# A change to a kernel

A Trainium2 kernel in Tile. Each change is traced through the code before it is run; then its result is given, and at the end why.

## The inputs

From the reference program:

~~~python
D_MODEL = 1024
BATCH = 1
SEQ = 2048
DEPTH = 1
N_META = 16
D_MIX = D_MODEL
D_CONV = D_MIX // 2
CONV_HEADS = 8
CONV_WIDTH = 3
D_RET = D_MIX - D_CONV
RET_HEADS = 4
RET_HEAD_DIM = D_RET // RET_HEADS
CHUNK = 128
ROPE_BASE = 10000.0
EPS = 1e-6
N_PROJ = 8
kernel_name = "hymba_conv_retention_hybrid"
_drawn_inputs = setup_inputs
def setup_inputs(seed: int = 0) -> dict:
    key = jax.random.key(seed)
    ks = jax.random.split(key, 8)
    x = jax.random.normal(ks[0], (BATCH, SEQ, D_MODEL), jnp.float32)
    meta = jax.random.normal(ks[1], (N_META, D_MODEL), jnp.float32)
    norm1_g = 1.0 + 0.02 * jax.random.normal(ks[2], (D_MODEL,), jnp.float32)
    w_in = jax.random.normal(ks[3], (D_MODEL, N_PROJ * D_CONV), jnp.float32) * D_MODEL ** -0.5
    conv_w = jax.random.normal(ks[4], (CONV_WIDTH, D_CONV), jnp.float32) * CONV_WIDTH ** -0.5
    ret_norm_g = 1.0 + 0.02 * jax.random.normal(ks[5], (D_RET,), jnp.float32)
    w_out = jax.random.normal(ks[6], (D_MIX, D_MODEL), jnp.float32) * D_MIX ** -0.5
    final_g = 1.0 + 0.02 * jax.random.normal(ks[7], (D_MODEL,), jnp.float32)
    return {"x": x, "meta": meta, "norm1_g": norm1_g, "w_in": w_in, "conv_w": conv_w,
            "ret_norm_g": ret_norm_g, "w_out": w_out, "final_g": final_g}
def setup_inputs(seed=0):
    import zlib
    import numpy as np
    out = dict(_drawn_inputs(seed))
    spreads = {}
    factors = {'norm1_g': 2.678, 'ret_norm_g': 7.685, 'final_g': 2.863}
    for name, (base, spread) in spreads.items():
        noise = np.random.default_rng([zlib.crc32(name.encode()), seed]).standard_normal(out[name].shape)
        drawn = base * np.exp(spread * noise) if base else spread * noise
        out[name] = __import__('jax').numpy.asarray(drawn.astype(out[name].dtype))
    for name, factor in factors.items():
        out[name] = (out[name] * factor).astype(out[name].dtype)
    return out
~~~

## The kernel

This version passes the check below. Lines that stand in the diff are not repeated here, as marked.

~~~python
from contextlib import ExitStack
import concourse.bass as bass
import concourse.tile as tile
from concourse import mybir
from concourse._compat import with_exitstack
from concourse.masks import make_identity
F32 = mybir.dt.float32
F32R = mybir.dt.float32r
BF16 = mybir.dt.bfloat16
# ... lines 10 to 27 stand in the diff
    freqs = (1.0 / (10000.0 ** (np.arange(half) / half))).astype(np.float32)
    pos = np.arange(NMETA + SEQ, dtype=np.float32)
    ang = (freqs[:, None] * pos[None, :]).astype(np.float64)
    cos, sin = np.cos(ang), np.sin(ang)
    rot = np.stack([np.concatenate([cos, cos], 0), np.concatenate([sin, -sin], 0)], 1)
    lg = np.log(np.float32(1.0) - np.float32(2.0) ** (-5.0 - np.arange(NG, dtype=np.float32)))
    lg = lg.astype(np.float32).astype(np.float64)
    i = np.arange(P, dtype=np.float64)
    causal = (i[None, :] >= i[:, None]).astype(np.float64)
    mask = np.stack([causal * np.exp(-(P + i[:, None] + 1) * g) for g in lg], 1)
    kd = np.stack([np.exp(-(i + 1) * g) for g in lg], 1)
    kd_meta = np.zeros((P, NG))
    kd_meta[:NMETA] = kd[P - NMETA :]
    row = np.stack([np.exp((P + i + 1) * g) * P**-0.5 for g in lg], 1)
    cols = np.concatenate([kd, kd_meta, row, row * row], 1)
    chunk_decay = [float(np.exp(P * g)) for g in lg]
    return {
        "rot": rot.astype(np.float32),
        "mask": mask.astype(np.float32),
        "cols": cols.astype(np.float32),
    }, chunk_decay
@with_exitstack
def hybrid_trunk(ctx: ExitStack, tc: tile.TileContext, t, out: bass.AP, chunk_decay):
    nc = tc.nc
    x = t["x"]
# ... lines 53 to 80 stand in the diff
        nc.vector.tensor_scalar(
# ... lines 82 to 114 stand in the diff
            in1=col.rearrange("p (a c) -> p a c", c=1).broadcast_to([n, a, n]),
            op=ALU.mult,
        )
        rp = ps_misc()
        nc.tensor.matmul(
# ... lines 120 to 397 stand in the diff
    from concourse.bass_utils import run_bass_kernel_spmd
# ... lines 399 to 420 stand in the diff
    nc = bacc.Bacc("TRN2", target_bir_lowering=False, num_devices=1)
    ins, aps = {}, {}
    for name, a in arrays.items():
        a = np.ascontiguousarray(a)
        ins[f"in_{name}"] = a
        aps[name] = nc.dram_tensor(f"in_{name}", a.shape, mybir.dt.from_np(a.dtype), kind="ExternalInput").ap()
    out = nc.dram_tensor("out_y", (SEQ, D), F32, kind="ExternalOutput").ap()
    with tile.TileContext(nc, schedule_with_timeline_sim=True) as tc:
        hybrid_trunk(tc, aps, out, chunk_decay)
    r = run_bass_kernel_spmd(nc, [ins], core_ids=[0])
    return r.results[0]["out_y"].reshape(1, SEQ, D)
~~~

## The check

Each version is built for the chip and then run in the instruction-level simulator with its race detector on. The run must end, and the outputs must be finite and agree with the reference within bounds. A version can fail by a data race, a semaphore race, a deadlock, NaN or inf, wrong values, a read of memory that it has not written, or a refusal by the build. The simulator fills memory that was never written with NaN and refuses most reads of bytes that still belong to an earlier tile. Tile gives a tile its slot at its first write; tiles of one tag take their slots in the order in which the code first writes them, while other ready work may be reordered; a deadlock over slots is found when the kernel is built.

## Change 1, to the kernel above

~~~diff
--- before.py
+++ after.py
@@ -10,18 +10,19 @@
 AF = mybir.ActivationFunctionType
 ALU = mybir.AluOpType
 P = 128
-WB, WR, XR = 4, 2, 2
 D = 1024
 SEQ = 2048
 NMETA = 16
 KT = D // P
 NG = 4
 EPS = 1e-6
-BLK = 512
-NR = SEQ // BLK
-CH = BLK // P
-W0 = NMETA + BLK
+HB = 512
+NR = 2
+BLK = SEQ // NR
+CH = HB // P
+KH = KT // 2
 CX, CB, CC, CG, Q, K, V, RG = range(8)
+RING, RAW, SUMS, GEN, COPIES = 4, 6, 2, 16, 2
 def retention_constants():
     import numpy as np
     half = P // 2
@@ -53,28 +54,102 @@
     const = ctx.enter_context(tc.tile_pool(name="const", bufs=1))
     sb = ctx.enter_context(tc.tile_pool(name="sb", bufs=2))
     ps = ctx.enter_context(tc.tile_pool(name="ps", bufs=4, space=bass.MemoryType.PSUM))
+    dram = ctx.enter_context(tc.tile_pool(name="dram", bufs=1, space=bass.MemoryType.DRAM))
     def ps_proj():
-        return ps.tile([P, BLK], F32, name="pj", tag="pj", bufs=4)
+        return ps.tile([P, HB], F32, name="pj", tag="pj", bufs=4)
     def ps_misc():
-        return ps.tile([P, BLK], F32, name="ms", tag="ms", bufs=4)
+        return ps.tile([P, HB], F32, name="ms", tag="ms", bufs=4)
+    def gen(name="g"):
+        return sb.tile([P, 2 + HB], F32, name=name, tag="g", bufs=GEN)
     def split(hi, lo, src):
         nc.scalar.copy(out=hi, in_=src)
         nc.vector.tensor_tensor(out=lo, in0=src, in1=hi.bitcast(F32), op=ALU.subtract)
-    def weight_unit(src, a, pieces=1):
-        raw = sb.tile([P, a, KT * P // a], F32, name="w_raw", tag="w_raw", bufs=WR)
-        hi = sb.tile([P, a, KT * P // a], F32R, name="w_hi", tag="w_hi", bufs=WB)
-        lo = sb.tile([P, a, KT * P // a], F32R, name="w_lo", tag="w_lo", bufs=WB)
-        src = src.rearrange("p (a b) -> p a b", a=a)
-        n = a // pieces
-        for i in range(pieces):
-            s = slice(i * n, (i + 1) * n)
-            nc.sync.dma_start(raw[:, s], src[:, s])
-            split(hi[:, s], lo[:, s], raw[:, s])
-        return hi, lo
-    def square_sum(src, ss):
-        junk = sb.tile([P, D], BF16, name="junk", tag="junk", bufs=1)
-        n = src.shape[0]
-        nc.scalar.activation(junk[:n], src, AF.Square, accum_out=ss)
+    def add(eng, out, a, b):
+        eng.tensor_tensor(out=out, in0=a, in1=b, op=ALU.add)
+    def sub(eng, out, a, b):
+        eng.tensor_tensor(out=out, in0=a, in1=b, op=ALU.subtract)
+    def stationary(loads):
+        raw = []
+        for load in loads:
+            a = sb.tile([P, HB], F32, name="ra", tag="ra", bufs=RAW)
+            load(a)
+            raw.append(a)
+        a11, a12, a21, a22 = raw
+        def parts(src):
+            hi = sb.tile([P, HB], F32R, name="wh", tag="wh", bufs=RING)
+            lo = sb.tile([P, HB], F32R, name="wl", tag="wl", bufs=RING)
+            split(hi, lo, src)
+            return hi, lo
+        def total(op, a, b):
+            s = sb.tile([P, HB], F32, name="sa", tag="sa", bufs=SUMS)
+            op(nc.gpsimd, s, a, b)
+            return s
+        w = [parts(a11), parts(a12)]
+        s1 = total(add, a21, a22)
+        s2 = total(sub, s1, a11)
+        w += [parts(s2), parts(s1)]
+        w.append(parts(total(sub, a11, a21)))
+        w.append(parts(total(sub, a12, s2)))
+        w.append(parts(a22))
+        return w, raw
+    def moving(blocks):
+        m = [[] for _ in range(7)]
+        for kt in range(KH):
+            b11, b12, b21, b22 = blocks(kt)
+            def parts(i, src):
+                hi = sb.tile([P, HB], F32R, name=f"mh{i}{kt}", tag=f"mh{i}{kt}", bufs=1)
+                lo = sb.tile([P, HB], F32R, name=f"ml{i}{kt}", tag=f"ml{i}{kt}", bufs=1)
+                split(hi, lo, src)
+                m[i].append((hi, lo))
+            def total(eng, a, b):
+                s = sb.tile([P, HB], F32, name="sa", tag="sa", bufs=SUMS)
+                sub(eng, s, a, b)
+                return s
+            parts(0, b11)
+            parts(1, b21)
+            t1 = total(nc.gpsimd, b12, b11)
+            t2 = total(nc.vector, b22, t1)
+            parts(2, t2)
+            parts(3, t1)
+            parts(4, total(nc.gpsimd, b22, b12))
+            parts(5, b22)
+            parts(6, total(nc.vector, b21, t2))
+        return m
+    def quad(loads, m, take, extra=None):
+        w, raw = stationary(loads)
+        if extra:
+            extra(raw)
+        def product(i, bank, first):
+            (wh, wl) = w[i]
+            for kt in range(KH):
+                ks = slice(kt * P, (kt + 1) * P)
+                mh, ml = m[i][kt]
+                for n, (a, b) in enumerate(((wl, mh), (wh, ml), (wh, mh))):
+                    nc.tensor.matmul(
+                        bank, a[:, ks], b, start=first and kt == 0 and n == 0, stop=kt == KH - 1 and n == 2,
+                        skip_group_check=not first,
+                    )
+        def copy(bank):
+            c = sb.tile([P, HB], F32, name="tc", tag="tc", bufs=COPIES)
+            nc.scalar.copy(out=c, in_=bank)
+            return c
+        xb = ps_proj()
+        product(0, xb, True)
+        c = copy(xb)
+        yb = ps_proj()
+        product(1, yb, True)
+        take(0, 0, yb, c)
+        product(2, xb, False)
+        u2 = copy(xb)
+        zb = ps_proj()
+        product(3, zb, True)
+        c = copy(zb)
+        product(4, xb, False)
+        take(1, 1, xb, c)
+        product(5, zb, False)
+        take(0, 1, zb, u2)
+        product(6, xb, False)
+        take(1, 0, xb, None)
     def rsqrt_mean(r, total):
         n, w = total.shape
         v = sb.tile([P, CH], F32, name="rs_v", tag="rs_v", bufs=4)
@@ -82,33 +157,9 @@
             out=v[:n, :w], in0=total, scalar1=1.0 / D, scalar2=EPS, op0=ALU.mult, op1=ALU.add
         )
         nc.gpsimd.tensor_tensor(out=r, in0=v[:n, :w], in1=neg_half[:n, :w], op=ALU.pow)
-    gain = const.tile([P, KT], F32, name="gain")
-    nc.scalar.dma_start(gain, t["norm1_g"])
-    def load_raw(r):
-        src = t["xT0"] if r == 0 else t["xT"][r - 1]
-        w = W0 if r == 0 else BLK
-        rows = []
-        for k in range(0, KT, 2):
-            xr = sb.tile([P, 2, W0], F32, name="xr", tag="xr", bufs=XR)
-            for j in range(2) if r == 0 else [slice(0, 2)]:
-                eng = nc.scalar if r == 0 else nc.sync
-                eng.dma_start(xr[:, j, :w], src[:, k : k + 2, :][:, j, :])
-            rows += [xr[:, 0, :w], xr[:, 1, :w]]
-        return rows
-    def split_x(r, xr):
-        w = W0 if r == 0 else BLK
-        xh = sb.tile([P, KT, W0], F32R, name="xh", tag="xh", bufs=1)
-        xl = sb.tile([P, KT, W0], F32R, name="xl", tag="xl", bufs=1)
-        for k in range(KT):
-            nc.scalar.mul(xh[:, k, :w], xr[k], gain[:, k : k + 1])
-            nc.vector.scalar_tensor_tensor(
-                out=xl[:, k, :w], in0=xr[k], scalar=gain[:, k : k + 1], in1=xh[:, k, :w].bitcast(F32),
-                op0=ALU.mult, op1=ALU.subtract,
-            )
-        return xh, xl
     def spread(col, n, dst):
         a = col.shape[1]
-        diag = sb.tile([P, CH, P], F32, name="diag", tag="y")
+        diag = sb.tile([P, HB], F32, name="rot", tag="rot", bufs=1).rearrange("p (a c) -> p a c", a=CH)
         nc.vector.tensor_tensor(
             out=diag[:n, :a, :n],
             in0=ident[:n, :n].rearrange("p (a c) -> p a c", a=1).broadcast_to([n, a, n]),
@@ -120,278 +171,355 @@
             rp[:, : a * n].rearrange("p (a c) -> p a c", a=a), ones[:n, :], diag[:n, :a, :n], start=True, stop=True
         )
         nc.scalar.copy(out=dst, in_=rp[:, : a * n])
-    def row_factors(r):
-        nm = NMETA if r == 0 else 0
-        w = nm + BLK
-        rr = sb.tile([P, W0], F32, name="rr", tag="rr", bufs=1)
-        rr2 = sb.tile([P, W0], F32, name="rr2", tag="rr2", bufs=1)
-        ys = []
-        if nm:
-            mt = sb.tile([P, D], F32, name="yo", tag="yo", bufs=CH)
-            nc.sync.dma_start(mt[:nm], t["meta"])
-            ss = sb.tile([P, CH], F32, name="ss", tag="ss", bufs=4)
-            square_sum(mt[:nm], ss[:nm, 0:1])
-            rc = sb.tile([P, CH], F32, name="rc", tag="rc")
-            rsqrt_mean(rc[:nm, 0:1], ss[:nm, 0:1])
-            spread(rc[:nm, 0:1], nm, rr[:, :nm])
-        ss = sb.tile([P, CH], F32, name="ss", tag="ss", bufs=4)
-        for c in range(CH):
-            y = sb.tile([P, D], F32, name="yo", tag="yo", bufs=CH)
-            row = r * BLK + c * P
-            nc.sync.dma_start(y, x[row : row + P, :])
-            square_sum(y, ss[:, c : c + 1])
-            ys.append(y)
-        rc = sb.tile([P, CH], F32, name="rc", tag="rc")
-        rsqrt_mean(rc, ss)
-        spread(rc, P, rr[:, nm:w])
-        nc.gpsimd.tensor_tensor(out=rr2[:, :w], in0=rr[:, :w], in1=rr[:, :w], op=ALU.mult)
-        rot_k = sb.tile([P, 2, W0], F32, name="rot_k", tag="rot_k", bufs=1)
-        rot_q = sb.tile([P, 2, W0], F32, name="rot_q", tag="rot_q", bufs=1)
-        p0 = NMETA + r * BLK - nm
-        nc.sync.dma_start(rot_k[:, :, :w], t["rot"][:, :, p0 : p0 + w])
-        for a in range(2):
-            nc.gpsimd.tensor_tensor(out=rot_q[:, a, :w], in0=rot_k[:, a, :w], in1=rr[:, :w], op=ALU.mult)
-            nc.gpsimd.tensor_tensor(out=rot_k[:, a, :w], in0=rot_q[:, a, :w], in1=rr[:, :w], op=ALU.mult)
-        return ys, rr, rr2, rot_k, rot_q
-    def project(section, g, xh, xl, blocks):
-        wh, wl = weight_unit(t["w_in"][section * NG + g], KT)
-        for off, n in blocks:
-            pj = ps_proj()
-            for i, (wt, xt) in enumerate(((wl, xh), (wh, xl), (wh, xh))):
-                for k in range(KT):
-                    nc.tensor.matmul(
-                        pj[:, :n], wt[:, k, :], xt[:, k, off : off + n],
-                        start=i == 0 and k == 0, stop=i == 2 and k == KT - 1,
-                    )
-            yield pj[:, :n], off, n
-    def row_products(acc, lhs_h, lhs_l, units, order, pieces=1):
-        first = True
-        for u in order:
-            wh, wl = weight_unit(units[u], 2, pieces)
-            for pj, off, n in acc:
-                for k in range(2):
-                    kt = 2 * u + k
-                    for i, (lt, wt) in enumerate(((lhs_l, wh), (lhs_h, wl), (lhs_h, wh))):
-                        nc.tensor.matmul(
-                            pj, lt[:, kt, off : off + n], wt[:, k, :],
-                            start=first and k == 0 and i == 0, stop=u == order[-1] and k == 1 and i == 2,
-                        )
-            first = False
-    def values(r, nm, xh, xl):
-        acc = [(ps_proj(), nm + c * P, P) for c in range(CH)]
-        if nm:
-            acc.append((ps_misc()[:nm], 0, nm))
-        row_products(acc, xh, xl, t["w_v"], range(KT // 2), 2 if r == 0 else 1)
-        v = sb.tile([P, CH, BLK], F32, name="v", tag="v", bufs=1)
-        for c in range(CH):
-            nc.scalar.copy(out=v[:, c, :], in_=acc[c][0])
-        vm = None
-        if nm:
-            vm = sb.tile([P, BLK], F32, name="vm", tag="vm", bufs=1)
-            nc.scalar.copy(out=vm[:nm], in_=acc[CH][0])
-        return v, vm
-    conv_carry = [None] * NG
-    state = [None] * NG
-    def conv_group(g, r, nm, xh, xl, rr, rr2, mh, ml):
-        with_meta = [(0, 272), (272, 256)] if nm else [(0, BLK)]
-        plain = [(nm, BLK)]
-        rows = slice(nm, nm + BLK)
-        u = sb.tile([P, 2 + W0], F32, name="u", tag="u")
-        if r == 0:
-            nc.gpsimd.memset(u[:, 0:2], 0.0)
-        else:
-            nc.gpsimd.tensor_copy(out=u[:, 0:2], in_=conv_carry[g])
-        for pj, off, n in project(CC, g, xh, xl, with_meta):
-            nc.vector.tensor_tensor(out=u[:, 2 + off : 2 + off + n], in0=pj, in1=rr2[:, off : off + n], op=ALU.mult)
-        for pj, off, n in project(CX, g, xh, xl, with_meta):
-            s = u[:, 2 + off : 2 + off + n]
-            nc.vector.tensor_tensor(out=s, in0=pj, in1=s, op=ALU.mult)
-        if r < NR - 1:
-            conv_carry[g] = sb.tile([P, 2], F32, name=f"carry{g}", tag=f"carry{g}")
-            nc.gpsimd.tensor_copy(out=conv_carry[g], in_=u[:, nm + BLK : nm + BLK + 2])
-        c = sb.tile([P, BLK], F32, name="mix", tag="mix")
-        nc.scalar.mul(c, u[:, 2 + nm : 2 + nm + BLK], conv_w[:, g, 2:3])
-        for tap in (1, 0):
-            nc.vector.scalar_tensor_tensor(
-                out=c, in0=u[:, tap + nm : tap + nm + BLK], scalar=conv_w[:, g, tap : tap + 1], in1=c,
-                op0=ALU.mult, op1=ALU.add,
-            )
-        sg = sb.tile([P, BLK], F32, name="gate", tag="gate")
-        for pj, _, _ in project(CG, g, xh, xl, plain):
-            nc.vector.tensor_tensor(out=sg, in0=pj, in1=rr[:, rows], op=ALU.mult)
-        nc.scalar.activation(sg, sg, AF.Silu)
-        nc.gpsimd.tensor_tensor(out=sg, in0=sg, in1=rr[:, rows], op=ALU.mult)
-        for pj, _, _ in project(CB, g, xh, xl, plain):
-            nc.vector.tensor_tensor(out=c, in0=pj, in1=c, op=ALU.mult)
-        nc.vector.tensor_tensor(out=c, in0=c, in1=sg, op=ALU.mult)
-        split(mh[:, g, :], ml[:, g, :], c)
-    def rotary(pj, off, n, dst, table):
-        h = P // 2
-        s = slice(off, off + n)
-        rot = sb.tile([P, BLK], F32, name="rot", tag="rot", bufs=1)
-        nc.vector.tensor_tensor(out=dst, in0=pj, in1=table[:, 0, s], op=ALU.mult)
-        nc.vector.tensor_tensor(out=rot[:h, :n], in0=pj[h:], in1=table[h:, 1, s], op=ALU.mult)
-        nc.vector.tensor_tensor(out=rot[h:, :n], in0=pj[:h], in1=table[:h, 1, s], op=ALU.mult)
-        nc.vector.tensor_tensor(out=dst, in0=dst, in1=rot[:, :n], op=ALU.add)
-    def head(h, r, nm, xh, xl, rr, rot_k, rot_q, v, vm, mh, ml):
-        with_meta = [(0, 272), (272, 256)] if nm else [(0, BLK)]
-        plain = [(nm, BLK)]
-        hs = slice(h * P, (h + 1) * P)
-        kT = sb.tile([P, W0], F32, name="kT", tag="kT")
-        for pj, off, n in project(K, h, xh, xl, with_meta):
-            rotary(pj, off, n, kT[:, off : off + n], rot_k)
-        qT = sb.tile([P, BLK], F32, name="qT", tag="qT")
-        for pj, off, n in project(Q, h, xh, xl, plain):
-            rotary(pj, off, n, qT, rot_q)
-        sg = sb.tile([P, BLK], F32, name="gate", tag="gate")
-        for pj, _, _ in project(RG, h, xh, xl, plain):
-            nc.vector.tensor_tensor(out=sg, in0=pj, in1=rr[:, nm : nm + BLK], op=ALU.mult)
-        nc.scalar.activation(sg, sg, AF.Silu)
-        if nm:
-            tp = ps_misc()
-            nc.tensor.transpose(tp[:nm, :P], kT[:, :nm], ident)
-            km = sb.tile([P, P], F32, name="km", tag="km", bufs=1)
-            nc.scalar.mul(km[:nm], tp[:nm, :P], kdm_col[:nm, h : h + 1])
-            up = ps_misc()
-            nc.tensor.matmul(up[:, :P], km[:nm], vm[:nm, hs], start=True, stop=True)
-            state[h] = sb.tile([P, P], F32, name=f"state{h}", tag=f"state{h}", bufs=2)
-            nc.vector.tensor_copy(out=state[h], in_=up[:, :P])
-        tp = ps_misc()
-        for c in range(CH):
-            nc.tensor.transpose(tp[:, c * P : (c + 1) * P], kT[:, nm + c * P : nm + (c + 1) * P], ident)
-        kd = sb.tile([P, CH, P], F32, name="kd", tag="kd")
-        nc.scalar.mul(kd.rearrange("p c d -> p (c d)"), tp, kd_col[:, h : h + 1])
-        sc = ps_misc().rearrange("p (c i) -> p c i", c=CH)
-        for c in range(CH):
-            nc.tensor.matmul(
-                sc[:, c, :], kT[:, nm + c * P : nm + (c + 1) * P], qT[:, c * P : (c + 1) * P], start=True, stop=True
-            )
-        pm = sb.tile([P, CH, P], F32, name="pm", tag="pm", bufs=1)
-        nc.vector.tensor_tensor(out=pm, in0=sc, in1=mask[:, h : h + 1, :].broadcast_to([P, CH, P]), op=ALU.mult)
-        up = ps_misc().rearrange("p (c d) -> p c d", c=CH)
-        for c in range(CH):
-            nc.tensor.matmul(up[:, c, :], kd[:, c, :], v[:, c, hs], start=True, stop=True)
-        states = [state[h]]
-        for c in range(CH if r < NR - 1 else CH - 1):
-            tag = f"state{h}" if c == CH - 1 else "state"
-            nxt = sb.tile([P, P], F32, name=tag, tag=tag, bufs=2 if c == CH - 1 else 6)
-            nc.vector.scalar_tensor_tensor(
-                out=nxt, in0=states[-1], scalar=chunk_decay[h], in1=up[:, c, :], op0=ALU.mult, op1=ALU.add
-            )
-            states.append(nxt)
-        state[h] = states[-1]
-        o = ps_misc().rearrange("p (c e) -> p c e", c=CH)
-        for c in range(CH):
-            nc.tensor.matmul(o[:, c, :], pm[:, c, :], v[:, c, hs], start=True, stop=False)
-            nc.tensor.matmul(o[:, c, :], qT[:, c * P : (c + 1) * P], states[c], start=False, stop=True)
-        st = sb.tile([P, CH, 6], F32, name="st", tag="st")
-        mv = sb.tile([P, CH, 2], F32, name="mv", tag="mv")
-        for c in range(CH):
-            nc.vector.bn_stats(out=st[:, c, :], in_=o[:, c, :])
-        for c in range(CH):
-            nc.vector.bn_aggr(out=mv[:, c, :], in_=st[:, c, :])
-        rs = sb.tile([P, CH, 1], F32, name="rs", tag="rs")
-        nc.vector.tensor_scalar(
-            out=rs, in0=mv[:, :, 1:2], scalar1=row2_col[:, h : h + 1], scalar2=EPS, op0=ALU.mult, op1=ALU.add
-        )
-        rp = sb.tile([P, CH, 1], F32, name="rp", tag="rp")
-        nc.gpsimd.tensor_tensor(out=rp, in0=rs, in1=neg_half.rearrange("p (c a) -> p c a", a=1), op=ALU.pow)
-        nc.vector.tensor_scalar(
-            out=rs, in0=rp, scalar1=row_col[:, h : h + 1], scalar2=None, op0=ALU.mult
-        )
-        y = sb.tile([P, CH, P], F32, name="y", tag="y")
-        for c in range(CH):
-            nc.vector.tensor_scalar(
-                out=y[:, c, :], in0=o[:, c, :], scalar1=mv[:, c, 0:1], scalar2=rs[:, c, :],
-                op0=ALU.subtract, op1=ALU.mult,
-            )
-        yT = ps_misc()
-        for c in range(CH):
-            nc.tensor.transpose(yT[:, c * P : (c + 1) * P], y[:, c, :], ident)
-        m = sb.tile([P, BLK], F32, name="mix", tag="mix")
-        nc.vector.scalar_tensor_tensor(
-            out=m, in0=yT, scalar=ret_g[:, h : h + 1], in1=sg, op0=ALU.mult, op1=ALU.mult
-        )
-        split(mh[:, NG + h, :], ml[:, NG + h, :], m)
-    def output(r, ys, mh, ml):
-        last = r == NR - 1
-        halves = [slice(i * BLK, (i + 1) * BLK) for i in range(2)]
-        ss = [sb.tile([P, CH], F32, name="ss", tag="ss", bufs=4) for _ in range(CH)]
-        def add(c, half, po):
-            cs = halves[half]
-            nc.vector.tensor_tensor(out=ys[c][:, cs], in0=po, in1=ys[c][:, cs], op=ALU.add)
-            junk = sb.tile([P, D], BF16, name="junk", tag="junk", bufs=1)
-            nc.scalar.activation(junk[:, :BLK], ys[c][:, cs], AF.Square, accum_out=ss[c][:, half : half + 1])
-        def finish(c):
-            tot = sb.tile([P, 1], F32, name="tot", tag="tot")
-            nc.vector.tensor_tensor(out=tot, in0=ss[c][:, 0:1], in1=ss[c][:, 1:2], op=ALU.add)
-            rs = sb.tile([P, 1], F32, name="rf", tag="rf")
-            rsqrt_mean(rs, tot)
-            row = r * BLK + c * P
-            for cs in halves if last else [slice(0, D)]:
-                nc.vector.scalar_tensor_tensor(
-                    out=ys[c][:, cs], in0=ys[c][:, cs], scalar=rs, in1=final_g[:, cs], op0=ALU.mult, op1=ALU.mult
-                )
-                nc.sync.dma_start(out[row : row + P, cs], ys[c][:, cs])
-        order = (2, 3, 0, 1)
-        for half in range(2):
-            units = t["w_out"][half]
-            if not (last and half == 1):
-                acc = [(ps_proj(), c * P, P) for c in range(CH)]
-                row_products(acc, mh, ml, units, order)
-                for c in range(CH):
-                    add(c, half, acc[c][0])
-                    if half == 1:
-                        finish(c)
-                continue
-            ws = {u: weight_unit(units[u], 2) for u in order}
-            for c in range(CH):
-                po = ps_proj()
-                tok = slice(c * P, (c + 1) * P)
-                for u in order:
-                    wh, wl = ws[u]
-                    for k in range(2):
-                        kt = 2 * u + k
-                        for i, (lt, wt) in enumerate(((ml, wh), (mh, wl), (mh, wh))):
-                            nc.tensor.matmul(
-                                po, lt[:, kt, tok], wt[:, k, :],
-                                start=u == order[0] and k == 0 and i == 0, stop=u == order[-1] and k == 1 and i == 2,
-                            )
-                add(c, half, po)
-                finish(c)
-    xs = split_x(0, load_raw(0))
+    gain = const.tile([P, KT], F32, name="gain")
+    nc.scalar.dma_start(gain, t["norm1_g"])
     ident = const.tile([P, P], F32, name="ident")
     make_identity(nc, ident)
     ones = const.tile([P, P], F32, name="ones")
     nc.gpsimd.memset(ones, 1.0)
     neg_half = const.tile([P, CH], F32, name="neg_half")
     nc.gpsimd.memset(neg_half, -0.5)
+    meta_s = const.tile([P, KT, NMETA], F32, name="meta_s")
     cols = const.tile([P, 4 * NG], F32, name="cols")
     conv_w = const.tile([P, NG, 3], F32, name="conv_w")
     ret_g = const.tile([P, NG], F32, name="ret_g")
     mask = const.tile([P, NG, P], F32, name="mask")
-    final_g = const.tile([P, D], F32, name="final_g")
     kd_col, kdm_col, row_col, row2_col = (cols[:, NG * i : NG * (i + 1)] for i in range(4))
+    def raw_slice(src):
+        a = sb.tile([P, HB], F32, name="ra", tag="ra", bufs=RAW)
+        nc.sync.dma_start(a, src)
+        return a
+    def normalise(a, kt, rr):
+        nc.vector.scalar_tensor_tensor(
+            out=a, in0=a, scalar=gain[:, kt : kt + 1], in1=rr, op0=ALU.mult, op1=ALU.mult
+        )
+        return a
+    def factors_first(src):
+        slices, acc = [], None
+        for kt in range(KT):
+            a = gen("x0")[:, :HB]
+            (nc.sync if kt % 2 else nc.scalar).dma_start(a, src(kt))
+            slices.append(a)
+        for kt in range(KT):
+            sq = sb.tile([P, HB], F32, name="tc", tag="tc", bufs=COPIES)
+            nc.scalar.activation(sq, slices[kt], AF.Square)
+            if acc is None:
+                acc = sq
+            else:
+                add(nc.vector, sq, sq, acc)
+                acc = sq
+        ss = ps_misc()
+        for c in range(CH):
+            nc.tensor.matmul(ss[:, c : c + 1], acc[:, c * P : (c + 1) * P], ones[:, 0:1], start=True, stop=True)
+        rc = sb.tile([P, CH], F32, name="rc", tag="rc")
+        rsqrt_mean(rc, ss[:, :CH])
+        return slices, rc
+    def factors(r, j):
+        ss = sb.tile([P, 2, CH], F32, name="ss", tag="ss")
+        for c in range(CH):
+            row = r * BLK + j * HB + c * P
+            for half in range(2):
+                a = gen("xk")[:, :HB]
+                nc.sync.dma_start(a, x[row : row + P, half * HB : (half + 1) * HB])
+                junk = sb.tile([P, HB], BF16, name="junk", tag="junk", bufs=1)
+                nc.scalar.activation(junk, a, AF.Square, accum_out=ss[:, half, c : c + 1])
+        add(nc.vector, ss[:, 0, :], ss[:, 0, :], ss[:, 1, :])
+        rc = sb.tile([P, CH], F32, name="rc", tag="rc")
+        rsqrt_mean(rc, ss[:, 0, :])
+        return rc
+    def row_factors(r):
+        rr = sb.tile([P, BLK], F32, name="rr", tag="rr", bufs=1)
+        for j in range(2):
+            spread(factors(r, j), P, rr[:, j * HB : (j + 1) * HB])
+        return rr
+    def moving_x(r, rr):
+        def blocks(kt):
+            return [
+                normalise(raw_slice(t["xT"][r, j, k]), k, rr[:, j * HB : (j + 1) * HB])
+                for k in (kt, kt + KH)
+                for j in range(2)
+            ]
+        return moving(blocks)
+    def first_moving_x():
+        rr = sb.tile([P, BLK], F32, name="rr", tag="rr", bufs=1)
+        sl = []
+        for j in range(2):
+            s, rc = factors_first(lambda kt: t["xT"][0, j, kt])
+            sl.append(s)
+            spread(rc, P, rr[:, j * HB : (j + 1) * HB])
+        def blocks(kt):
+            return [
+                normalise(sl[j][k], k, rr[:, j * HB : (j + 1) * HB]) for k in (kt, kt + KH) for j in range(2)
+            ]
+        return moving(blocks)
+    def normalise_meta():
+        w = KT * NMETA
+        raw = gen("mt")[:, :w].rearrange("p (k c) -> p k c", k=KT)
+        nc.sync.dma_start(raw, t["metaT"])
+        sq = gen("sq")[:, :w].rearrange("p (k c) -> p k c", k=KT)
+        nc.vector.tensor_tensor(out=sq, in0=raw, in1=raw, op=ALU.mult)
+        ss = ps_misc()
+        for kt in range(KT):
+            nc.tensor.matmul(ss[:NMETA, 0:1], sq[:, kt, :], ones[:, 0:1], start=kt == 0, stop=kt == KT - 1)
+        rc = sb.tile([P, CH], F32, name="rc", tag="rc")
+        rsqrt_mean(rc[:NMETA, 0:1], ss[:NMETA, 0:1])
+        rm = sb.tile([P, NMETA], F32, name="rm", tag="rm", bufs=1)
+        spread(rc[:NMETA, 0:1], NMETA, rm)
+        for kt in range(KT):
+            nc.vector.scalar_tensor_tensor(
+                out=meta_s[:, kt, :], in0=raw[:, kt, :], scalar=gain[:, kt : kt + 1], in1=rm,
+                op0=ALU.mult, op1=ALU.mult,
+            )
+    def meta_products(raw, dst):
+        pm = ps_misc()
+        for i in range(2):
+            for kt in range(KT):
+                w = raw[2 * i + kt // KH]
+                ks = slice(kt % KH * P, (kt % KH + 1) * P)
+                nc.tensor.matmul(
+                    pm[:, i * NMETA : (i + 1) * NMETA], w[:, ks], meta_s[:, kt, :], start=kt == 0, stop=kt == KT - 1
+                )
+        nc.scalar.copy(out=dst.rearrange("p i c -> p (i c)"), in_=pm[:, : 2 * NMETA])
+    def w_loads(n):
+        return [lambda a, i=i: nc.sync.dma_start(a, t["w_in"][n, i]) for i in range(4)]
+    mixed = [
+        dram.tile([2, 2, 2, P, KH, P], F32, name=f"mixed{b}", tag=f"mixed{b}") for b in range(SEQ // HB)
+    ]
+    def store_mixed(r, j, kt, m):
+        d = mixed[2 * r + j]
+        nc.sync.dma_start(
+            d[:, :, kt // KH, :, kt % KH, :].rearrange("a i p c -> p a i c"),
+            m.rearrange("p (a i c) -> p a i c", a=2, i=2),
+        )
+    conv_carry = [None] * NG
+    state = [None] * NG
+    def conv_group(g, r, m):
+        u = [gen("u") for _ in range(2)]
+        mp = sb.tile([P, 2, NMETA], F32, name="mp", tag="mp")
+        def take(i, j, pp, c):
+            s = u[j][:, 2:]
+            if i == 0:
+                add(nc.vector, s, pp, c)
+                return
+            if c is not None:
+                add(nc.vector, c, pp, c)
+                pp = c
+            nc.vector.tensor_tensor(out=s, in0=pp, in1=s, op=ALU.mult)
+        quad(w_loads(2 * (NG + g)), m, take, (lambda raw: meta_products(raw, mp)) if r == 0 else None)
+        if r == 0:
+            nc.gpsimd.tensor_tensor(
+                out=u[0][:, 0:2], in0=mp[:, 0, NMETA - 2 :], in1=mp[:, 1, NMETA - 2 :], op=ALU.mult
+            )
+        else:
+            nc.gpsimd.tensor_copy(out=u[0][:, 0:2], in_=conv_carry[g])
+        nc.gpsimd.tensor_copy(out=u[1][:, 0:2], in_=u[0][:, HB : HB + 2])
+        if r < NR - 1:
+            conv_carry[g] = sb.tile([P, 2], F32, name=f"carry{g}", tag=f"carry{g}", bufs=1)
+            nc.gpsimd.tensor_copy(out=conv_carry[g], in_=u[1][:, HB : HB + 2])
+        cs, sgs = [], [None, None]
+        for j in range(2):
+            c = gen("c")[:, :HB]
+            nc.scalar.mul(c, u[j][:, 2:], conv_w[:, g, 2:3])
+            for tap in (1, 0):
+                nc.vector.scalar_tensor_tensor(
+                    out=c, in0=u[j][:, tap : tap + HB], scalar=conv_w[:, g, tap : tap + 1], in1=c,
+                    op0=ALU.mult, op1=ALU.add,
+                )
+            cs.append(c)
+        def take(i, j, pp, c):
+            if i == 0:
+                sgs[j] = gen("sg")[:, :HB]
+                add(nc.vector, sgs[j], pp, c)
+                nc.scalar.activation(sgs[j], sgs[j], AF.Silu)
+                nc.gpsimd.tensor_tensor(out=cs[j], in0=cs[j], in1=sgs[j], op=ALU.mult)
+                return
+            if c is not None:
+                add(nc.vector, c, pp, c)
+                pp = c
+            nc.vector.tensor_tensor(out=cs[j], in0=pp, in1=cs[j], op=ALU.mult)
+        quad(w_loads(2 * (NG + g) + 1), m, take)
+        for j in range(2):
+            store_mixed(r, j, g, cs[j])
+    def rotary(a, table):
+        h = P // 2
+        w = a.shape[1]
+        rot = sb.tile([P, HB], F32, name="rot", tag="rot", bufs=1)
+        nc.vector.tensor_tensor(out=rot[:h, :w], in0=a[h:], in1=table[h:, 1, :], op=ALU.mult)
+        nc.vector.tensor_tensor(out=rot[h:, :w], in0=a[:h], in1=table[:h, 1, :], op=ALU.mult)
+        nc.vector.tensor_tensor(out=a, in0=a, in1=table[:, 0, :], op=ALU.mult)
+        add(nc.vector, a, a, rot[:, :w])
+    def head(h, r, m, rot_t):
+        k, v = [None, None], [None, None]
+        tables = [rot_t[:, :, NMETA + j * HB : NMETA + (j + 1) * HB] for j in range(2)]
+        mp = sb.tile([P, 2, NMETA], F32, name="mp", tag="mp")
+        def take(i, j, pp, c):
+            d = gen("kv")[:, :HB]
+            if c is None:
+                nc.scalar.copy(out=d, in_=pp)
+            else:
+                add(nc.vector, d, pp, c)
+            if i == 0:
+                rotary(d, tables[j])
+                k[j] = d
+            else:
+                v[j] = d
+        quad(w_loads(2 * h), m, take, (lambda raw: meta_products(raw, mp)) if r == 0 else None)
+        if r == 0:
+            rotary(mp[:, 0, :], rot_t[:, :, :NMETA])
+            tp = ps_misc()
+            nc.tensor.transpose(tp[:NMETA, :P], mp[:, 0, :], ident)
+            nc.tensor.transpose(tp[:NMETA, P : 2 * P], mp[:, 1, :], ident)
+            kvm = sb.tile([P, 2 * P], F32, name="kvm", tag="kvm", bufs=1)
+            nc.scalar.mul(kvm[:NMETA, :P], tp[:NMETA, :P], kdm_col[:NMETA, h : h + 1])
+            nc.scalar.copy(out=kvm[:NMETA, P:], in_=tp[:NMETA, P : 2 * P])
+            up = ps_misc()
+            nc.tensor.matmul(up[:, :P], kvm[:NMETA, :P], kvm[:NMETA, P:], start=True, stop=True)
+            state[h] = sb.tile([P, P], F32, name=f"state{h}", tag=f"state{h}", bufs=1)
+            nc.vector.tensor_copy(out=state[h], in_=up[:, :P])
+        states = [state[h]]
+        vt = []
+        for j in range(2):
+            tp = ps_misc()
+            for c in range(CH):
+                nc.tensor.transpose(tp[:, c * P : (c + 1) * P], k[j][:, c * P : (c + 1) * P], ident)
+            kd = gen("kd")[:, :HB]
+            nc.scalar.mul(kd, tp, kd_col[:, h : h + 1])
+            tp = ps_misc()
+            for c in range(CH):
+                nc.tensor.transpose(tp[:, c * P : (c + 1) * P], v[j][:, c * P : (c + 1) * P], ident)
+            vj = gen("vj")[:, :HB]
+            nc.scalar.copy(out=vj, in_=tp)
+            vt.append(vj)
+            last = r == NR - 1 and j == 1
+            up = ps_misc()
+            for c in range(CH - last):
+                cs = slice(c * P, (c + 1) * P)
+                nc.tensor.matmul(up[:, cs], kd[:, cs], vj[:, cs], start=True, stop=True)
+            for c in range(CH - last):
+                keep = j == 1 and c == CH - 1
+                tag = f"state{h}" if keep else "state"
+                nxt = sb.tile([P, P], F32, name=tag, tag=tag, bufs=1 if keep else 2 * CH)
+                nc.vector.scalar_tensor_tensor(
+                    out=nxt, in0=states[-1], scalar=chunk_decay[h], in1=up[:, c * P : (c + 1) * P],
+                    op0=ALU.mult, op1=ALU.add,
+                )
+                states.append(nxt)
+        q, sg = [None, None], [None, None]
+        def take(i, j, pp, c):
+            d = gen("qg")[:, :HB]
+            if c is not None:
+                add(nc.vector, d, pp, c)
+            if i == 0:
+                rotary(d, tables[j])
+                q[j] = d
+            else:
+                nc.scalar.activation(d, pp if c is None else d, AF.Silu)
+                sg[j] = d
+        quad(w_loads(2 * h + 1), m, take)
+        state[h] = states[-1]
+        for j in range(2):
+            sc = ps_misc()
+            for c in range(CH):
+                cs = slice(c * P, (c + 1) * P)
+                nc.tensor.matmul(sc[:, cs], k[j][:, cs], q[j][:, cs], start=True, stop=True)
+            pm = gen("pm")[:, :HB]
+            nc.vector.tensor_tensor(
+                out=pm.rearrange("p (c i) -> p c i", c=CH), in0=sc.rearrange("p (c i) -> p c i", c=CH),
+                in1=mask[:, h : h + 1, :].broadcast_to([P, CH, P]), op=ALU.mult,
+            )
+            o = ps_misc()
+            for c in range(CH):
+                cs = slice(c * P, (c + 1) * P)
+                nc.tensor.matmul(o[:, cs], pm[:, cs], vt[j][:, cs], start=True, stop=False)
+                nc.tensor.matmul(o[:, cs], q[j][:, cs], states[j * CH + c], start=False, stop=True)
+            st = sb.tile([P, CH, 6], F32, name="st", tag="st")
+            mv = sb.tile([P, CH, 2], F32, name="mv", tag="mv")
+            for c in range(CH):
+                nc.vector.bn_stats(out=st[:, c, :], in_=o[:, c * P : (c + 1) * P])
+            for c in range(CH):
+                nc.vector.bn_aggr(out=mv[:, c, :], in_=st[:, c, :])
+            rs = sb.tile([P, CH, 1], F32, name="rs", tag="rs")
+            nc.vector.tensor_scalar(
+                out=rs, in0=mv[:, :, 1:2], scalar1=row2_col[:, h : h + 1], scalar2=EPS, op0=ALU.mult, op1=ALU.add
+            )
+            rp = sb.tile([P, CH, 1], F32, name="rp", tag="rp")
+            nc.gpsimd.tensor_tensor(out=rp, in0=rs, in1=neg_half.rearrange("p (c a) -> p c a", a=1), op=ALU.pow)
+            nc.vector.tensor_scalar(out=rs, in0=rp, scalar1=row_col[:, h : h + 1], scalar2=None, op0=ALU.mult)
+            y = gen("y")[:, :HB]
+            for c in range(CH):
+                cs = slice(c * P, (c + 1) * P)
+                nc.vector.tensor_scalar(
+                    out=y[:, cs], in0=o[:, cs], scalar1=mv[:, c, 0:1], scalar2=rs[:, c, :],
+                    op0=ALU.subtract, op1=ALU.mult,
+                )
+            yT = ps_misc()
+            for c in range(CH):
+                cs = slice(c * P, (c + 1) * P)
+                nc.tensor.transpose(yT[:, cs], y[:, cs], ident)
+            nc.vector.scalar_tensor_tensor(
+                out=sg[j], in0=yT, scalar=ret_g[:, h : h + 1], in1=sg[j], op0=ALU.mult, op1=ALU.mult
+            )
+            store_mixed(r, j, KH + h, sg[j])
+    def output(pair, m, final_g):
+        d = mixed[pair // 2]
+        loads = [
+            lambda a, i=i, k=k: nc.sync.dma_start(a.rearrange("p (k c) -> p k c", k=KH), d[pair % 2, i, k])
+            for i in range(2)
+            for k in range(2)
+        ]
+        ys = [[None, None], [None, None]]
+        ss = sb.tile([P, 2, 2], F32, name="so", tag="so")
+        for i in range(2):
+            for j in range(2):
+                y = gen("yo")[:, :HB]
+                row = (2 * pair + i) * P
+                nc.sync.dma_start(y, x[row : row + P, j * HB : (j + 1) * HB])
+                ys[i][j] = y
+        def take(i, j, pp, c):
+            y = ys[i][j]
+            if c is not None:
+                add(nc.gpsimd, y, y, c)
+            add(nc.vector, y, pp, y)
+            junk = sb.tile([P, HB], BF16, name="junk", tag="junk", bufs=1)
+            nc.scalar.activation(junk, y, AF.Square, accum_out=ss[:, i, j : j + 1])
+        quad(loads, m, take)
+        for i in range(2):
+            tot = sb.tile([P, 1], F32, name="tot", tag="tot")
+            add(nc.vector, tot, ss[:, i, 0:1], ss[:, i, 1:2])
+            rs = sb.tile([P, 1], F32, name="rf", tag="rf")
+            rsqrt_mean(rs, tot)
+            row = (2 * pair + i) * P
+            for j in range(2):
+                cs = slice(j * HB, (j + 1) * HB)
+                y = ys[i][j]
+                nc.vector.scalar_tensor_tensor(
+                    out=y, in0=y, scalar=rs, in1=final_g[:, cs], op0=ALU.mult, op1=ALU.mult
+                )
+                nc.sync.dma_start(out[row : row + P, cs], y)
+    m = first_moving_x()
+    normalise_meta()
+    nc.sync.dma_start(cols, t["cols"])
+    nc.sync.dma_start(conv_w, t["conv_w"])
+    nc.sync.dma_start(ret_g, t["ret_norm_g"])
+    nc.sync.dma_start(mask, t["mask"])
     for r in range(NR):
-        nm = NMETA if r == 0 else 0
-        xh, xl = xs
-        v, vm = values(r, nm, xh, xl)
-        ys, rr, rr2, rot_k, rot_q = row_factors(r)
-        if r == 0:
-            nc.sync.dma_start(cols, t["cols"])
-            nc.sync.dma_start(conv_w, t["conv_w"])
-            nc.sync.dma_start(ret_g, t["ret_norm_g"])
-            nc.sync.dma_start(mask, t["mask"])
-            nc.sync.dma_start(final_g, t["final_g"].partition_broadcast(P))
-        mh = sb.tile([P, KT, BLK], F32R, name="mh", tag="mh", bufs=1)
-        ml = sb.tile([P, KT, BLK], F32R, name="ml", tag="ml", bufs=1)
+        rot_t = sb.tile([P, 2, NMETA + BLK], F32, name="rot_t", tag="rot_t", bufs=1)
+        p0 = r * BLK
+        nc.sync.dma_start(rot_t, t["rot"][:, :, p0 : p0 + NMETA + BLK])
         for h in range(NG):
-            head(h, r, nm, xh, xl, rr, rot_k, rot_q, v, vm, mh, ml)
+            head(h, r, m, rot_t)
+        rr = row_factors(r + 1) if r < NR - 1 else None
         for g in range(NG):
-            conv_group(g, r, nm, xh, xl, rr, rr2, mh, ml)
+            conv_group(g, r, m)
         if r < NR - 1:
-            xs = split_x(r + 1, load_raw(r + 1))
-        output(r, ys, mh, ml)
+            m = moving_x(r + 1, rr)
+    def blocks(kt):
+        return [raw_slice(t["w_out"][k, j]) for k in (kt, kt + KH) for j in range(2)]
+    m = moving(blocks)
+    final_g = sb.tile([P, BLK], F32, name="final_g", tag="rr", bufs=1)
+    nc.sync.dma_start(final_g, t["final_g"].partition_broadcast(P))
+    for pair in range(SEQ // (2 * P)):
+        output(pair, m, final_g)
 def kernel(x, meta, norm1_g, w_in, conv_w, ret_norm_g, w_out, final_g):
     import numpy as np
     import concourse.bacc as bacc
@@ -399,22 +527,20 @@
     tables, chunk_decay = retention_constants()
     x = np.asarray(x).reshape(SEQ, D)
     meta, w_in, w_out = np.asarray(meta), np.asarray(w_in), np.asarray(w_out)
-    x_t = x.reshape(NR, BLK, KT, P).transpose(0, 3, 2, 1)
-    x_t0 = np.concatenate([meta, x[:BLK]], 0).reshape(NMETA + BLK, KT, P).transpose(2, 1, 0)
-    w_feat = w_in.reshape(KT, P, 8 * NG, P).transpose(2, 1, 0, 3).reshape(8 * NG, P, KT * P)
-    w_val = w_in[:, V * BLK : (V + 1) * BLK].reshape(KT // 2, 2, P, BLK).transpose(0, 2, 1, 3)
-    w_cols = w_out.reshape(KT // 2, 2, P, 2, BLK).transpose(3, 0, 2, 1, 4)
+    x_t = x.reshape(NR, 2, HB, KT, P).transpose(0, 1, 3, 4, 2)
+    pairs = [(K, V), (Q, RG)], [(CC, CX), (CG, CB)]
+    tiles = [[s * NG + g for s in pair] for kind in pairs for g in range(NG) for pair in kind]
+    w_tiles = w_in.reshape(2, KH, P, 8 * NG, P).transpose(3, 0, 2, 1, 4).reshape(8 * NG, 2, P, HB)
+    w_quads = np.stack([w_tiles[pair] for pair in tiles]).reshape(len(tiles), 4, P, HB)
     arrays = {
         "x": x,
-        "xT0": x_t0,
-        "xT": x_t[1:],
-        "meta": meta,
+        "xT": x_t,
+        "metaT": meta.reshape(NMETA, KT, P).transpose(2, 1, 0),
         "norm1_g": np.asarray(norm1_g).reshape(KT, P).transpose(1, 0),
-        "w_in": w_feat,
-        "w_v": w_val.reshape(KT // 2, P, 2 * BLK),
+        "w_in": w_quads,
         "conv_w": np.asarray(conv_w).reshape(3, NG, P).transpose(2, 1, 0),
         "ret_norm_g": np.asarray(ret_norm_g).reshape(NG, P).transpose(1, 0),
-        "w_out": w_cols.reshape(2, KT // 2, P, 2 * BLK),
+        "w_out": w_out.reshape(KT, P, 2, HB).transpose(0, 2, 1, 3),
         "final_g": np.asarray(final_g),
         **tables,
     }
~~~

### Trace

1. The diff in order.
- Constants: `HB = 512`, `NR = 2`, `BLK = 1024`, `KH = 4`; depths `RING, RAW, SUMS, GEN, COPIES = 4, 6, 2, 16, 2`.
- Pools: a DRAM pool; `ps_proj`/`ps_misc` at width 512, 4 bufs each; `gen` gives [P, 514] tiles of tag `g`.
- `weight_unit` and `square_sum` give way to `stationary`, `moving` and `quad`: tags `ra`, `wh`, `wl`, `sa`, `tc`, 56 `mh*`/`ml*` tiles, banks `xb`, `yb`, `zb`.
- `spread` builds its diagonal in tag `rot`.
- The norm, meta and row-factor code is rewritten (`factors_first`, `factors`, `moving_x`, `normalise_meta`, `meta_products`).
- `conv_group`, `rotary`, `head` and `output` become `take` callbacks given to `quad`; the mixed rows go through DRAM tiles `mixed{b}`.
- The main loop and the host layouts (`w_quads`, `xT`, `metaT`, `w_out`) change.

2. PSUM: tag `pj` 4 x 2 KiB and tag `ms` 4 x 2 KiB make 8 banks, all that the Trainium skill's PSUM page gives. It fits exactly.

3. SBUF per partition, rounded to 32 bytes. Moving tiles 56 x 2048 = 114688. `g` 16 x 2080 = 33280. `wh`+`wl` 16384. `ra` 12288. `sa` 4096. `tc` 4096. `rot` 2048. `rr` 4096. `rot_t` 2 x 1040 x 4 = 8320. `junk` 1024. `state` 8 x 512 = 4096, `state0..3` 2048. `kvm` 1024. Small tags (`rc`, `ss`, `rs_v`, `mp`, `rm`, carries, `st`, `mv`, `rs`, `rp`, `so`, `tot`, `rf`) 1280. Constants 3808. Total 212576. The SBUF page's 224 KiB less 16 KiB is about 208 KiB, so only a few hundred bytes remain.

4. Is the seven-product algebra right? `w` holds a11, a12, S2 = a21+a22-a11, S1 = a21+a22, a11-a21, a12-S2, a22. `m` holds b11, b21, T2 = b22-b12+b11, T1 = b12-b11, b22-b12, b22, b21-T2.
- `xb` = P0, copied to `c`; `yb` = P1; `take(0, 0)` gets P0+P1 = C11.
- `xb` += S2·T2, copied as `u2`; `zb` = S1·T1, copied to `c`; `xb` += P4; `take(1, 1)` gets C22.
- `zb` += P5; `take(0, 1)` with `u2` gets C12.
- `xb` += a22·(b21-T2); `take(1, 0)` gets C21.
The four blocks are correct. The call order is (0,0), (1,1), (0,1), (1,0).

5. Accumulation without a start: `product(2, xb, False)` issues `start=False` over the 512 columns that product 0 wrote. By the PSUM page the written bits stay set until the next clear, and a clear covers one bank; `yb` and `zb` are other banks. The later products therefore add.

6. Can `sa` with 2 slots or the ring of 4 lock up? In `stationary`, S1 and S2 fill both `sa` slots. `a11 - a21` takes S1's slot after `parts(s1)`. `a12 - s2` still reads S2, but the third sum's slot comes free after its own split. That split needs a fifth `wh`, freed by product 0, which needs only the first pair. Product 1 frees the next and product 2 the next. Slots come from a free pool, so no cycle forms.

7. `tc` with 2 slots: `c` and `u2` fill it; the second `c` takes the first one's slot after `take(0, 0)`. `u2` survives until `take(0, 1)`. In order.

8. Tag `g` at the start: 8 slices for j=0 and 8 for j=1 fill all 16; they free up as `blocks(kt)` splits them, with no further `g` tile needed meanwhile. A head needs 4 `kv`, 4 `kd`/`vj`, 4 `qg`, then `pm` and `y`, with frees between. It closes.

9. Callbacks against the call order of step 4. `head`: each call creates its own `d` and writes it before reading it. The branch `c is None` writes by a copy for `kv`, and by the Silu directly from `pp` for `qg`. No call reads another's tile.

10. `output`: `ys[i][j]` is filled by `nc.sync.dma_start(y, x[...])` before `quad`, so any order reads loaded data.

11. `conv_group`, first callback. `u = [gen("u") for _ in range(2)]` only names the tiles. The writers of columns `2:` are inside `take`: for `i == 0`, `add(nc.vector, s, pp, c)`; for `i == 1`, `nc.vector.tensor_tensor(out=s, in0=pp, in1=s, op=ALU.mult)`, which reads `s`. First trip, g=0, r=0:
- call (0,0): `u[0][:, 2:]` = C11, a write.
- call (1,1): `c` = `pp`+`c`, then `s = u[1][:, 2:]` is read as `in1`.
Has anything written `u[1]` by then? Its i=0 writer is call (0,1), third in `quad`. The halo writes `u[1][:, 0:2]` come after `quad` and touch columns 0 and 1 only. Nothing has written those 512 columns.

12. Could Tile move call (0,1) ahead? Dependencies follow the code order: call (0,1) overwrites what call (1,1) read and wrote, so it stays later. Call (1,1) is thus the first write of `u[1]` and gives it its slot, while reading that slot's content. By then all 16 `g` slots have held `x0` slices and later head tiles, so the operand is an earlier tile's bytes or unwritten memory. This happens in every g and both r. Had the read been allowed, (0,1) would then overwrite the product, leaving `u[1]` as CC alone: wrong values as well.

13. Second callback of `conv_group`: both sections multiply into `cs[j]`, which the tap loop wrote before this `quad`. (1,1) before (0,1) is harmless there.

14. Stores and loads through `mixed`: rows 2r+j for b run 0 to 3, and `output(pair)` reads `mixed[pair // 2]`, pairs 0 to 7. Writers stand earlier in the code, under the same DRAM tiles. Covered.

15. Forecast: space, banks, algebra and slots hold. The read of `u[1][:, 2:]` at call (1,1), ahead of its i=0 write, occurs on every schedule in the first conv group. It is met as a read of bytes the tile never wrote, before any output comparison could show wrong values.

Verdict before the run: it reads memory that it has not written, or goes out of bounds (chance of passing: 4 in 100).

### Result

The version read memory that it had not written, or went out of bounds.

~~~text
RuntimeError: Attempt to read data for sbuf tensor u_2418 (id: 535) accessed memory that's potentially conflicting with
  - xk_2340 (line 63, id: 499)
~~~

## Trying a fix

Step 11 found it: `u_2418` is `u[1]`, read as `in1=s` at call (1,1) before its `i == 0` write, in a slot whose bytes still belong to `xk_2340` from `row_factors(1)`. The first call for each half must write; the `i == 0` test assumes another order.

~~~diff
--- before.py
+++ after.py
@@ -299,5 +299,5 @@
         def take(i, j, pp, c):
             s = u[j][:, 2:]
-            if i == 0:
+            if i == j:
                 add(nc.vector, s, pp, c)
                 return
~~~

Calls (0,0) and (1,1) come first for their halves, and both carry a `c`, so each writes `u[j][:, 2:]`. Call (0,1) then multiplies with `u2` added, and (1,0) straight from its bank; the product commutes. No tile or byte is added. The other callbacks write before they read. What remains is a fault that the early stop hid, in the second round, the `mixed` round trip or the error bounds. Chance of passing: 87 in 100.

The patched version passed the check.

The pass confirms that letting call (1,1) write `u[1][:, 2:]` and call (0,1) multiply removes the refused read and leaves the values within bounds; the patched version was not run on a chip. It cures the fault and gives up nothing of the change. "The first call for each half must write" is too strong: that call could also keep its block in a tile of its own. The other callbacks show no such slip.

## Why change 1 failed

The rule that decides the case is the check's stated one: the simulator refuses most reads of bytes that still belong to an earlier tile, and a tile gets its slot only at its first write. Before the change, the `CC` loop of `conv_group` wrote every column of `u` that the `CX` loop then read and multiplied into.

A chip would be harmed by the code's own order: (0,1) overwrites the product, leaving `u[1]` as CC without CX (not run).

The trace in hindsight. The forecast before the run was right. Steps 11 and 12 decided it: the call order of step 4 against the `i == 0` writer of `u[1]`, then the first-write rule for slots. Step 12 names "`x0` slices and later head tiles" as the slots' earlier holders; the last `g` tiles that the code makes before the first group are the 2 x 4 x 2 = 16 `xk` tiles of `row_factors(1)`. Step 3 recounts to 212576 against about 208 KiB, leaving only a few hundred bytes. The second fault of step 12, the overwritten product, is absent from the patched version, where (1,1) writes and (0,1) multiplies. The build settles the doubts on space and slots in steps 3 to 8; the passing run settles those on the algebra, for the simulator only.

To carry over. When a shared routine delivers blocks to a callback in a fixed order, run that order through every callback that updates a tile in place, and check for each index that the initialising call comes before the one that reads it.
